# A change to a kernel

A Trainium2 kernel in Tile. Each change is traced through the code before it is run; then its result is given, and at the end why.

## The inputs

From the reference program:

~~~python
D_MODEL = 1024
BATCH = 1
SEQ = 2048
DEPTH = 1
DEC_BATCH = 1
DEC_SEQ = 32
PAST_LEN = 2048
CHUNK = 64
PAST_CHUNKS = 8
BAND = PAST_CHUNKS * CHUNK
W_LRU = D_MODEL // 2
LRU_BLOCKS = 8
LRU_BLOCK = W_LRU // LRU_BLOCKS
CONV_W = 4
RG_C = 8.0
HEAD_DIM = 64
W_ATT = D_MODEL // 2
N_HEADS = W_ATT // HEAD_DIM
MAX_REL = 256
PLE_DIM = 256
EPS = 1e-6
NEG = -1e30
IN_WIDTH = 2 * W_LRU + 4 * W_ATT
SPLITS = [W_LRU, 2 * W_LRU, 2 * W_LRU + W_ATT, 2 * W_LRU + 2 * W_ATT, 2 * W_LRU + 3 * W_ATT]
kernel_name = 'hybrid_rglru_chunkband_stream_step'
_drawn_inputs = setup_inputs
def setup_inputs(seed: int = 0) -> dict:
    key = jax.random.key(seed)
    ks = jax.random.split(key, 32)
    nrm = lambda k, s, sc: jax.random.normal(k, s, jnp.float32) * sc
    keep_s = min(BAND, PAST_LEN)
    u = jax.random.uniform(ks[20], (DEPTH, W_LRU), jnp.float32, 0.9, 0.999) ** (1.0 / RG_C)
    return {
        'x_prompt': nrm(ks[0], (BATCH, SEQ, D_MODEL), 1.0),
        'x_sample': nrm(ks[1], (DEC_BATCH, DEC_SEQ, D_MODEL), 1.0),
        'p_prompt': nrm(ks[2], (DEPTH, BATCH, SEQ, PLE_DIM), 1.0),
        'p_sample': nrm(ks[3], (DEPTH, DEC_BATCH, DEC_SEQ, PLE_DIM), 1.0),
        'cache_k': nrm(ks[4], (DEPTH, DEC_BATCH, keep_s, N_HEADS, HEAD_DIM), 1.0),
        'cache_v': nrm(ks[5], (DEPTH, DEC_BATCH, keep_s, N_HEADS, HEAD_DIM), 1.0),
        'state_conv': nrm(ks[6], (DEPTH, DEC_BATCH, CONV_W - 1, W_LRU), 1.0),
        'state_lru': nrm(ks[7], (DEPTH, DEC_BATCH, W_LRU), 0.5),
        'norm_g': 1.0 + nrm(ks[8], (DEPTH, D_MODEL), 0.01),
        'w_in': nrm(ks[9], (DEPTH, D_MODEL, IN_WIDTH), D_MODEL ** -0.5),
        'conv_w': nrm(ks[10], (DEPTH, CONV_W, W_LRU), CONV_W ** -0.5),
        'conv_b': nrm(ks[11], (DEPTH, W_LRU), 0.01),
        'gate_a_w': nrm(ks[12], (DEPTH, LRU_BLOCKS, LRU_BLOCK, LRU_BLOCK), LRU_BLOCK ** -0.5),
        'gate_a_b': nrm(ks[13], (DEPTH, W_LRU), 0.01),
        'gate_x_w': nrm(ks[14], (DEPTH, LRU_BLOCKS, LRU_BLOCK, LRU_BLOCK), LRU_BLOCK ** -0.5),
        'gate_x_b': nrm(ks[15], (DEPTH, W_LRU), 0.01),
        'lru_lambda': jnp.log(u / (1.0 - u)),
        'q_norm_g': 1.0 + nrm(ks[16], (DEPTH, HEAD_DIM), 0.01),
        'k_norm_g': 1.0 + nrm(ks[17], (DEPTH, HEAD_DIM), 0.01),
        'rel_bias': nrm(ks[18], (DEPTH, 2 * MAX_REL + 1, N_HEADS), 0.1),
        'w_out': nrm(ks[19], (DEPTH, W_LRU + W_ATT, D_MODEL), (W_LRU + W_ATT) ** -0.5),
        'ple_norm_g': 1.0 + nrm(ks[21], (DEPTH, D_MODEL), 0.01),
        'w_ple_gate': nrm(ks[22], (DEPTH, D_MODEL, D_MODEL), D_MODEL ** -0.5),
        'w_ple_proj': nrm(ks[23], (DEPTH, PLE_DIM, D_MODEL), PLE_DIM ** -0.5),
    }
def setup_inputs(seed=0):
    import zlib
    import numpy as np
    out = dict(_drawn_inputs(seed))
    spreads = {}
    factors = {'cache_k': 2.861,
     'norm_g': 5.959,
     'gate_a_b': 53.511,
     'gate_x_b': 34.258,
     'q_norm_g': 8.0,
     'k_norm_g': 5.711,
     'rel_bias': 8.0,
     'ple_norm_g': 64.0,
     'conv_b': 6.633}
    for name, (base, spread) in spreads.items():
        noise = np.random.default_rng([zlib.crc32(name.encode()), seed]).standard_normal(out[name].shape)
        drawn = base * np.exp(spread * noise) if base else spread * noise
        out[name] = __import__('jax').numpy.asarray(drawn.astype(out[name].dtype))
    for name, factor in factors.items():
        out[name] = (out[name] * factor).astype(out[name].dtype)
    return out
~~~

## The kernel

This version passes the check below. Parts that the changes do not touch are left out, as marked.

~~~python
import math
from contextlib import ExitStack, nullcontext
import concourse.bass as bass
import concourse.tile as tile
from concourse import mybir
from concourse._compat import with_exitstack
F32 = mybir.dt.float32
F16 = mybir.dt.float16
BF16 = mybir.dt.bfloat16
U32 = mybir.dt.uint32
AF = mybir.ActivationFunctionType
OP = mybir.AluOpType
AX = mybir.AxisListType
PSUM = bass.MemoryType.PSUM
DRAM = bass.MemoryType.DRAM
D = 1024
SEQ = 2048
NS = 32
NT = SEQ // 128
CW = 256
NCH = SEQ // CW
H = 8
HD = 64
# ... lines 24 to 26 left out
SAMPLE = -1
LAG, SP = 5, 3
# ... lines 29 to 36 left out
):
    nc = tc.nc
    def pool(name, bufs=1, space=None, stack=ctx, side="left"):
        kw = dict(name=name, bufs=bufs)
        if space is not DRAM:
            kw["side"] = side
        if space is not None:
            kw["space"] = space
        if space is not DRAM:
            kw["reuse_waits"] = "tile"
        return stack.enter_context(tc.tile_pool(**kw))
    cp = pool("const")
    dp = pool("dram", space=DRAM)
    sm = pool("small", bufs=2)
# ... lines 51 to 59 left out
    def floor2(dst, src):
        nc.vector.tensor_scalar(dst, src, 1e-30, None, op0=OP.max)
        nc.vector.tensor_scalar(dst.bitcast(U32), dst.bitcast(U32), EXPMASK, None, op0=OP.bitwise_and)
    ident, ones = cp.tile([128, 128], BF16, name="ident"), cp.tile([128, 128], BF16, name="ones")
# ... lines 64 to 79 stand in the diff
        nc.gpsimd.tensor_tensor(dst, dst, pw[:R, :n], op=OP.pow)
    def absmax(dst, src):
        nc.vector.tensor_reduce(dst, src, axis=AX.X if len(src.shape) == 2 else AX.XY, op=OP.max,
                                apply_absolute_value=True)
# ... lines 84 to 90 left out
    scP, nscP, iscP, ratS, sS, mbS, mgq = (c1(f"s{j}") for j in range(7))
    gkq0, gkqP, gkS = (c1(f"gkq{j}", HD) for j in range(3))
    gqS = gkq0
    xT_s = cp.tile([128, 16, NS], F16, name="xT_s")
    hl_s = cp.tile([128, 2, 4, NS], F16, name="hl_s")
    def rows(i):
        return NS if i == SAMPLE else 128
# ... lines 98 to 109 stand in the diff
    we_d = dp.tile([128, 2, 2, 2, 512], F16, name="wed")
    def w_max(absums, after=None):
        m = sm.tile([128, 1], F32, tag="m", name="m")
        nc.vector.tensor_reduce(m, absums, axis=AX.X, op=OP.max)
        ma = sm.tile([128, 1], F32, tag="ma", name="ma")
        all_max(ma, m, after)
        return ma
    def w_factors(ma, gcol, gsrc, u, u_mul):
        mul = 2.0 ** 14
        if gcol is not None:
            nc.vector.tensor_scalar(ma, ma, gb[:, gcol:gcol + 1], None, op0=OP.mult)
            mul = 2.0 ** 13
        r = sm.tile([128, 1], F32, tag="r", name="r")
        nc.vector.reciprocal(r, ma)
        nc.vector.tensor_scalar(u, ma, u_mul / mul, None, op0=OP.mult)
        sg = sm.tile([128, 8], F32, tag="sg", name="sg")
        if gcol is not None:
# ... lines 127 to 130 left out
    def split(hi, lo, src, s, hi_eng="pool"):
# ... lines 132 to 137 left out
        nc.vector.scalar_tensor_tensor(lo, src, s, hi, op0=OP.mult, op1=OP.subtract)
    def T(tag, shape, dtype, bufs, p):
        return p.tile(shape, dtype, tag=tag, name=tag, bufs=bufs)
    def bc(v, R, n=HD):
# ... lines 142 to 146 left out
    def products(ps, R, l, r, first, last):
        for j, (a, e) in enumerate(((0, 0), (0, 1), (1, 0))):
            if R == NS:
                m = nc.tensor.matmul(ps[j * NS:(j + 1) * NS], lhsT=l(a), rhs=r(e), start=first, stop=last)
            else:
                m = nc.tensor.matmul(ps[:R], lhsT=l(a), rhs=r(e), start=first and j == 0, stop=last and j == 2)
        return m
    def sum3(z, ps):
        nc.scalar.activation(z[:NS], ps[:NS], AF.Copy)
        for j in range(1, 3):
            nc.vector.tensor_tensor(z[:NS], ps[j * NS:(j + 1) * NS], z[:NS], op=OP.add)
    esr, esp, esl, es0 = ExitStack(), ExitStack(), ExitStack(), ExitStack()
    wp = pool("wbig", bufs=4, side="right")
    xtp = pool("xt", stack=esr, side="right")
    pv = pool("pv", stack=esr, side="right")
    pr = pool("pr", stack=esp, side="right")
    wlp = pool("wlp", stack=esl)
    lc = pool("lc", stack=esl)
# ... lines 165 to 173 stand in the diff
        all_max(gb[:, j:j + 1], gmax[:, j:j + 1])
    def Tp(tag, shape, dtype=F32, bufs=1):
        return (pv if tag in ("t512", "vTo", "ga") else pr).tile(shape, dtype, tag=tag, name=tag, bufs=bufs)
    xraw, xTa, xT = {}, {}, {}
# ... lines 178 to 181 left out
    def prep_x(i):
        R, x = rows(i), xraw.pop(i)
        xn = Tp("xn", [128, 2, D], F16)
        ssq = sm.tile([128, 1], F32, tag="ssq", name="ssq")
        nc.scalar.activation(xn[:R, 0], x[:R], AF.Square, scale=2.0 ** -8, accum_out=ssq[:R])
        rs = sm.tile([128, 1], F32, tag="rs", name="rs")
# ... lines 188 to 201 left out
    def load_w_in(b, sts):
        c0 = 1024 + b * 512 if b < 4 else (b - 4) * 512
# ... lines 204 to 207 left out
    def prep_w_in(b, sts):
# ... lines 209 to 212 left out
        with tc.high_priority():
            ma = w_max(a)
# ... lines 215 to 219 left out
    pj, last_mm = {}, []
    def proj(i, b):
        R = rows(i)
        ps = ps_p.tile([128, 512], F32, tag="p", name="psp")
        for k in range(8):
            m = products(ps, R, lambda a: xTa[i][:, a * 8 + k, :R], lambda e: wA[b][:, k, e], k == 0, k == 7)
        last_mm[:] = [m]
        if i == SAMPLE:
            z = Tp("t512", [128, 512], F32, 2)
            sum3(z, ps)
            ps = z
        pj[i, b] = ps
        POST[b](i)
    def head_norm(ps, R, mul, add):
        sq = Tp("t512", [128, 512], F32, 2)
        nc.scalar.activation(sq[:R], ps[:R], AF.Square)
        ssq = sm.tile([128, H], F32, tag="ssqh", name="ssqh")
        nc.vector.tensor_reduce(ssq[:R], heads(sq, R), axis=AX.X, op=OP.add)
        f = sm.tile([128, H], F32, tag="fh", name="fh")
        rstd(f[:R], ssq[:R], mul, add[:R], H)
        return f
    def post_k(i):
        R, ps = rows(i), pj.pop((i, 1))
        f = head_norm(ps, R, 2.0 ** -6, e_k)
        kf = Tp("t512", [128, 512], F32, 2)
        nc.vector.tensor_tensor(heads(kf, R), heads(ps, R), bc(f[:R], R), op=OP.mult)
        if i == SAMPLE or i >= NT - 4:
            ko = Tp("t512", [128, 512], F32, 2)
            nc.gpsimd.tensor_tensor(heads(ko, R), heads(kf, R), gain(gk_b, R), op=OP.mult)
            nc.sync.dma_start(out_sk if i == SAMPLE else out_pk[(i - NT + 4) * 128:(i - NT + 5) * 128, :], ko[:R])
        nc.gpsimd.tensor_tensor(heads(kf, R), heads(kf, R), gain(gkS if i == SAMPLE else gkqP, R), op=OP.mult)
        kN = Tp("kN", [128, H, 2, HD], F16)
        nc.scalar.activation(kN[:R, :, 0], heads(kf, R), AF.Copy)
# ... lines 253 to 259 stand in the diff
        qf = Tp("t512", [128, 512], F32, 2)
        nc.vector.tensor_tensor(heads(qf, R), heads(ps, R), bc(f[:R], R), op=OP.mult)
        if i == SAMPLE:
            nc.gpsimd.tensor_tensor(heads(qf, R), heads(qf, R), gain(gqS, R), op=OP.mult)
        qN = Tp("qN", [128, 2, 512], F16)
        nc.scalar.activation(qN[:R, 0], qf[:R], AF.Copy)
        nc.gpsimd.tensor_tensor(qN[:R, 1], qf[:R], qN[:R, 0], op=OP.subtract)
        t = Tp("qTo", [128, 8, 128], F16, 1)
        nc.sync.dma_start_transpose(out=t[:, :, :R], in_=qN[:R].rearrange("p a b -> p (a b)"))
        nc.sync.dma_start(q_d[i], t[:, :, :R])
    def post_v(i):
        R, ps = rows(i), pj.pop((i, 2))
        t = Tp("vTo", [128, 2, 512], F16, 2)
        nc.scalar.activation(t[:R, 0], ps[:R], AF.Copy, scale=2.0 ** -20)
        nc.vector.scalar_tensor_tensor(t[:R, 1], ps[:R], 2.0 ** -20, t[:R, 0], op0=OP.mult, op1=OP.subtract)
        if i == SAMPLE or i >= NT - 4:
# ... lines 276 to 282 stand in the diff
        nc.scalar.activation(sg[:R], ps[:R], AF.Sigmoid, scale=u_g[:R])
        t = Tp("ga", [128, 512], F32, 1)
        nc.vector.scalar_tensor_tensor(t[:R], ps[:R], u_g[:R], sg[:R], op0=OP.mult, op1=OP.mult)
        nc.sync.dma_start(ga_d[i], t[:R])
    POST = {0: post_q, 1: post_k, 2: post_v, 3: post_g}
    def stg_tile():
        return T("stg", [128, 2, 512], F32, 3, pr)
    def background():
        def load(src):
            st = stg_tile()
            nc.sync.dma_start(st, src)
            return st
        def cache(src, j):
            return src[0, 0, j * 256:(j + 1) * 256].rearrange("(t p) h d -> p t (h d)", p=128)
        def bound(src):
            m = sm.tile([128, 2], F32, tag="ckm", name="ckm")
            for j in range(2):
                st = load(cache(src, j))
                yield
# ... lines 302 to 308 stand in the diff
        absmax(mgq, gk_b)
        nc.vector.scalar_tensor_tensor(m, mgq, 8.0, m, op0=OP.mult, op1=OP.max)
        floor2(mbS, m)
        nc.vector.reciprocal(sS, mbS)
# ... lines 313 to 316 left out
        nc.vector.tensor_scalar(ratS, mbS, 2.0 ** -28, iscP, op0=OP.mult, op1=OP.mult)
# ... lines 318 to 320 left out
        for j in range(2):
            st = load(cache(cache_k, j))
            yield
            for d in range(2):
                src = st[:, d].rearrange("p (h d) -> p h d", h=H)
                kN = Tp("kN", [128, H, 2, HD], F16)
                nc.scalar.activation(kN[:, :, 0], src, AF.Copy, scale=sS)
# ... lines 328 to 334 stand in the diff
        nc.vector.tensor_copy(mbV, m)
        nc.vector.reciprocal(sV, mbV)
        nc.vector.tensor_scalar(sV, sV, 2.0 ** 14, None, op0=OP.mult)
        nc.vector.reciprocal(ratC, u_v)
        nc.vector.tensor_scalar(ratC, ratC, mbV, 2.0 ** -34, op0=OP.mult, op1=OP.mult)
        for j in range(2):
            st = load(cache(cache_v, j))
            yield
# ... lines 343 to 350 stand in the diff
        jobs = [(u_out[n], None, 0, 1.0, block(w_out[0], wo_d[n], n)) for n in range(2)]
        jobs += [(u_pg[n], 1, PG, 2.0 ** -11, block(w_ple_gate[0], wg_d[n], n)) for n in range(2)]
        jobs.append((u_pe, None, 0, 0.5, [(w_ple_proj[0, :, n * 512:(n + 1) * 512], we_d[:, n], 0) for n in range(2)]))
        for u, gcol, gsrc, um, parts in jobs:
            a = sm.tile([128, 4], F32, tag="absT", name="absT")
            def get(src):
                return load(src.rearrange("(k p) n -> p k n", p=128))
            nxt = get(parts[0][0])
            for j in range(len(parts)):
                st = nxt
                nxt = get(parts[(j + 1) % len(parts)][0])
# ... lines 362 to 369 stand in the diff
                if j + 1 < len(parts):
                    nxt = get(parts[j + 1][0])
                yield
                for k in range(2):
                    hl = Tp("hlA", [128, 2, 512], F16, 2)
                    s = sg[:, k0 + k:k0 + k + 1] if gcol is not None else sg[:, 0:1]
                    split(hl[:, 0], hl[:, 1], st[:, k], s)
                    nc.sync.dma_start(dst[:, k], hl)
    lt = []
    def TL(tag, shape, dtype=F32, bufs=1):
        return lt[0].tile(shape, dtype, tag=tag, name=tag, bufs=bufs)
    def TC(name, shape, dtype=F32):
        return lc.tile(shape, dtype, name=name)
    gw, gwl = (TC(n, [128, 2, 4, 128], F16) for n in ("gw", "gwl"))
    sx, bxs, cl, bnd, ug = TC("sx", [128, 4]), TC("bxs", [128, 4]), TC("cl", [128, 4]), TC("bnd", [128, 2, 4]), TC("ug", [128, 1])
    small = TC("small", [128, 32])
    def lru_factors():
        g4 = stg_tile()
# ... lines 388 to 414 left out
        gm = sm.tile([128, 1], F32, tag="mm", name="gm")
# ... lines 416 to 444 left out
    def l_proj(c, g):
        n = width(c)
        pt = ps_x.tile([128, 2, CW], F32, tag="x", name="psx")
        for j in range(2):
            i = 0
            for k in range(8):
                for a, e in ((0, 0), (0, 1), (1, 0)):
                    if c == SAMPLE:
                        rhs, o = xT_s[:, e * 8 + k], pt[:, j, :n]
                    else:
                        rhs = xT[c][:, :, e * 8 + k, :]
                        o = pt[:, j].rearrange("p (a b) -> p a b", a=2)
                    m = nc.tensor.matmul(o, lhsT=wl[j][:, k, a, g * 128:(g + 1) * 128], rhs=rhs, start=i == 0, stop=i == 23)
                    i += 1
        last_mm[:] = [m]
        if g == 0:
            b = "s" if c == SAMPLE else ""
            C[c] = {k: TL(k + b, [128, 4, n if b else CW], F32, nb) for k, nb in (("i4", 1 if b else 2), ("sl4", 1 if b else 2))}
        xl = TL("xl", [128, CW + 3])
        if c == 0:
            nc.vector.memset(xl[:, 0:3], 0.0)
        elif c == SAMPLE:
            nc.vector.tensor_copy(xl[:, 0:3], col[:, SCV + 3 * g:SCV + 3 * g + 3])
        else:
            nc.vector.tensor_copy(xl[:, 0:3], hist[g])
        nc.scalar.activation(xl[:, 3:3 + n], pt[:, 0, :n], AF.Copy, scale=u_xl)
        z = C[c]["sl4"][:, g, :n]
        nc.vector.tensor_scalar(z, pt[:, 1, :n], u_gl, None, op0=OP.mult)
        hb = small[:, (16 if c == SAMPLE else 0) + 3 * g:][:, :3] if c in (SAMPLE, NCH - 1) else \
            sm.tile([128, 3], F32, tag=f"hist{g}", name=f"hist{g}")
        nc.vector.tensor_copy(hb, xl[:, n:n + 3])
        if c != SAMPLE:
            hist[g] = hb
        xc = C[c]["i4"][:, g, :n]
        nc.gpsimd.tensor_scalar(xc, xl[:, 0:n], col[:, CWT + g:CWT + g + 1], col[:, CB + g:CB + g + 1],
                                op0=OP.mult, op1=OP.add)
        for k in range(1, 4):
            nc.vector.scalar_tensor_tensor(xc, xl[:, k:k + n], col[:, CWT + 4 * k + g:CWT + 4 * k + g + 1],
                                           xc, op0=OP.mult, op1=OP.add)
    def l_split(c, g):
        n = width(c)
        xc = C[c]["i4"][:, g, :n]
        X = TL("X", [128, 2, CW], F16, 2)
# ... lines 488 to 493 left out
    def l_gates(c, g):
        n = width(c)
        if g == 0:
            b = "s" if c == SAMPLE else ""
            for k in ("r4", "th4", "sq4"):
                C[c][k] = TL(k + b, [128, 4, n if b else CW])
        r, xc, i = (C[c][k][:, g, :n] for k in ("r4", "i4", "th4"))
        l_split(c, g)
        X = xs_l.pop((c, g))
        pt = ps_g.tile([128, 2, CW], F32, tag="g", name="psg")
        with tc.issue_after(last_mm[0].ins):
            for o in range(2):
                for w in (gw, gwl):
                    nc.tensor.matmul(pt[:, o, :n], lhsT=w[:, o, g], rhs=X[:, o, :n], start=w is gw, stop=w is gwl)
        for o in range(2):
            q, w = slice(o * 64, o * 64 + 64), slice((1 - o) * 64, (2 - o) * 64)
            nc.scalar.activation(r[q], pt[q, o, :n], AF.Sigmoid, scale=ug[q], bias=col[q, BA + g:BA + g + 1])
            nc.scalar.activation(i[q], pt[w, o, :n], AF.Sigmoid, scale=ug[w], bias=bxs[w, g:g + 1])
        nc.gpsimd.tensor_tensor(xc, i, xc, op=OP.mult)
    def l_tail(c):
# ... lines 514 to 533 left out
        nc.vector.tensor_tensor(z, t["i4"][:, :, :n], z, op=OP.mult)
        t["mm"] = sm.tile([128, 1], F32, tag="mm", name="mm")
        absmax(t["mm"], z)
# ... lines 537 to 543 stand in the diff
        if c == SAMPLE:
            split(hl_s[:, 0], hl_s[:, 1], m, s)
            return
        hl = TL("hl", [128, 2, 2, 4, 128], F16)
        m = m.rearrange("p g (t w) -> p t g w", t=2)
        for j in range(2):
# ... lines 550 to 562 stand in the diff
    def run(*gens):
        for g in gens:
            for _ in g:
                pass
    def staging():
        return [T("stw", [128, 2, 512], F32, 8, st0) for _ in range(4)]
# ... lines 569 to 575 left out
    nc.sync.dma_start(gq_b, bass.AP(tensor=gains.tensor, offset=gains.offset, ap=[[0, 128], [1, HD]]))
    nc.sync.dma_start(gk_b, bass.AP(tensor=gains.tensor, offset=gains.offset + HD, ap=[[0, 128], [1, HD]]))
    with tc.issue_after(prep_x(0).ins):
# ... lines 579 to 585 left out
    ext_d = dp.tile([H, 511], F32, name="ext_d")
# ... lines 587 to 616 left out
    proj(0, 2)
    proj(2, 0)
    prep_x(3)
    prep_w_in(4, stg[4])
    proj(1, 2)
    proj(2, 2)
# ... lines 623 to 625 left out
    proj(3, 1)
    lru_factors()
    es_lt = es0.pop_all()
    proj(3, 0)
    prep_w_in(3, stg[3])
    es_lt.close()
    lt.append(pool("lt", stack=esl))
    ls = l_steps(0)
    for i, b in ((3, 2), (0, 3), (1, 3), (2, 3), (3, 3)):
# ... lines 635 to 640 stand in the diff
            load_x(2 * c)
        elif n == 4:
            prep_x(2 * c)
# ... lines 644 to 649 left out
    prep_x(5)
    lss = l_steps(SAMPLE)
    for c in range(2, NCH - 2):
# ... lines 653 to 683 stand in the diff
        pass
    load_x(2 * c + 2)
# ... lines 686 to 706 stand in the diff
    def load_w(src, name):
        t = wp.tile([128, 8, 2, 512], F16, tag="w", name=name)
# ... lines 709 to 726 stand in the diff
    ao = pool("ao")
# ... lines 728 to 743 stand in the diff
            if i == SAMPLE:
                for e in range(2):
                    nc.sync.dma_start(t[r * 64:(r + 1) * 64, e, :, :NS], q_d[i][e * 64:(e + 1) * 64])
            else:
                nc.sync.dma_start(t[r * 64:(r + 1) * 64], q_d[i].rearrange("(e d) j n -> d e j n", e=2))
        qT[i] = t
# ... lines 750 to 779 stand in the diff
        return [tuple(u + p + 2 * j for j in range(m)) for u in range(0, H, 2 * m) for p in range(2)]
    def unit_parts(i, u):
        hs, W = unit_heads(i)[u], 128 * (min(i, 4) + 1)
        if i == SAMPLE:
            return [(h, NS, slice(j * NS, (j + 1) * NS), 0) for j, h in enumerate(hs)], 512 + NS, 640
        return [(h, 128, slice(0, 128), j * W) for j, h in enumerate(hs)], W, W * len(hs)
    def u_scores(i, u):
        ks = keys_of(i)
        ps = ps_s.tile([128, 640], F32, tag="s", name="pss")
# ... lines 789 to 799 stand in the diff
        if i == SAMPLE:
            S = biasS[u]
            nc.vector.scalar_tensor_tensor(S[:, :W], ps[:, :W], ratS, S[:, :W], op0=OP.mult, op1=OP.add)
            nc.vector.tensor_reduce(mx, S[:, :W], axis=AX.X, op=OP.max)
        else:
            S = T("S", [128, 640], F32, 3, ch)
            for j, (h, _, _, c0) in enumerate(parts):
                nc.vector.tensor_tensor_reduce(out=S[:, c0:c0 + W], in0=ps[:, c0:c0 + W], in1=bias[:, h, 640 - W:],
                                               op0=OP.add, op1=OP.max, scale=1.0, scalar=-3e38, accum_out=mx[:, j:j + 1])
        nb = sm.tile([128, m], F32, tag=f"nb{m}", name="nb", bufs=3)
        nc.vector.tensor_scalar(nb, mx, nscP, LN1024, op0=OP.mult, op1=OP.add)
        for j in range(m):
            e, c0 = (u, 0) if i == SAMPLE else parts[j][0::3]
            nc.scalar.activation(S[:, c0:c0 + W], S[:, c0:c0 + W], AF.Exp, bias=nb[:, j:j + 1], scale=scP,
                                 accum_out=sums[i][:, e:e + 1])
        units[i, u] = S
    def u_split(i, u):
        P = units[i, u]
        parts, W, WP = unit_parts(i, u)
        W = W if i == SAMPLE else WP
        hl = T("Phl", [128, 1280], F16, 3, ch)
        v = hl[:, :2 * WP].rearrange("p (a b) -> p a b", a=2)
        if W < WP:
            nc.gpsimd.memset(v[:, :, W:], 0.0)
        if u % 2:
            nc.gpsimd.tensor_scalar(v[:, 0, :W], P[:, :W], 1.0, 1.0, op0=OP.mult, op1=OP.mult)
        else:
            nc.scalar.activation(v[:, 0, :W], P[:, :W], AF.Copy)
        nc.vector.tensor_tensor(v[:, 1, :W], P[:, :W], v[:, 0, :W], op=OP.subtract)
        t = T("PT", [128, 10, 128], F16, 4, ch)
        nc.sync.dma_start_transpose(out=t[:, :WP // 64], in_=hl[:, :2 * WP])
        units[i, u] = t
    def u_pv(i, u):
        t, ks = units.pop((i, u)), keys_of(i)
        nk = len(ks)
        parts, _, WP = unit_parts(i, u)
# ... lines 836 to 844 stand in the diff
                for m, (a, e) in enumerate(((0, 0), (0, 1), (1, 0))):
                    for h, _, rw, c0 in together:
                        o0 = (u if i == SAMPLE else h) * HD
                        nc.tensor.matmul(o[rw, o0:o0 + HD], lhsT=t[:n, a * (WP // 128) + c0 // 128 + j, rw],
                                         rhs=v[:n, e, h * HD:h * HD + HD], start=first and m == 0, stop=last and m == 2)
    def halves(src, R, mb, tag, W, p, bufs):
        m = sm.tile([128, 1], F32, tag="hm", name="hm")
        absmax(m[:R], src[:R])
        floor2(mb[:R], m[:R])
        r = sm.tile([128, 1], F32, tag="hr", name="hr")
        nc.vector.reciprocal(r[:R], mb[:R])
        nc.vector.tensor_scalar(r[:R], r[:R], 2.0 ** 14, None, op0=OP.mult)
        n = T(f"{tag}n", [128, 2 * W], F16, 1, p)
        split(n[:R, :W], n[:R, W:], src[:R], r[:R])
        t = T(f"{tag}T", [128, W // 64, 128], F16, bufs, p)
        nc.sync.dma_start_transpose(out=t[:, :, :R], in_=n[:R])
        return t
    S = {}
    def a_out(i):
        R, o = rows(i), acc.pop(i)
# ... lines 865 to 870 left out
            nc.vector.scalar_tensor_tensor(a2, acc.pop("cache")[:, :2 * HD], ratC, a2, op0=OP.mult, op1=OP.add)
# ... lines 872 to 880 left out
        mb = sm.tile([128, 1], F32, tag="amb", name="amb", bufs=4)
        S[i] = {"A": halves(at_, R, mb, "A", 512, ao, 2), "mb": mb}
    def o_load(i):
        R, s = rows(i), S.setdefault(("o", i), {})
        h = T("h", [128, D], F32, 3, ot)
        p = T("p", [128, 256], F32, 1, ot)
        nc.sync.dma_start(h[:R], x_sample[0] if i == SAMPLE else x_prompt[0, i * 128:(i + 1) * 128, :])
        nc.sync.dma_start(p[:R], p_sample[0, 0] if i == SAMPLE else p_prompt[0, 0, i * 128:(i + 1) * 128, :])
        if i == SAMPLE:
            s["L"] = hl_s
        else:
            s["L"] = T("L", [128, 2, 4, 128], F16, 2, ot)
            nc.sync.dma_start(s["L"], hl_d[i])
        s["h"] = h
        mb = sm.tile([128, 1], F32, tag="pmb", name="pmb")
        s["pT"] = halves(p, R, mb, "p", 256, ot, 2)
        cP = sm.tile([128, 1], F32, tag="cP", name="cP", bufs=3)
        nc.vector.tensor_scalar(cP[:R], mb[:R], u_pe[:R], 2.0 ** -14, op0=OP.mult, op1=OP.mult)
        s["cP"] = cP
    def o_out(i):
        R, s = rows(i), S["o", i]
# ... lines 902 to 904 left out
        nc.vector.tensor_scalar(cA[:R, 0], cAf[:R], s["mb"][:R], None, op0=OP.mult)
        nc.vector.tensor_scalar(cA[:R, 1], cLf[:R], mbL[:R, lc_:lc_ + 1], None, op0=OP.mult)
        h, L = s["h"], s["L"]
        for j in (1, 0):
            for half in range(2):
# ... lines 910 to 915 left out
                if i == SAMPLE:
                    z = T("gt", [128, 512], F32, 3, ot)
# ... lines 918 to 920 left out
                if half == 1 and j == 0:
                    hn = T("hn", [128, 2, D], F16, 1, ot)
                    ssq = sm.tile([128, 1], F32, tag="ssq", name="ssq")
                    nc.scalar.activation(hn[:R, 0], h[:R], AF.Square, scale=2.0 ** -8, accum_out=ssq[:R])
                    rs = sm.tile([128, 1], F32, tag="rs", name="rs")
                    rstd(rs[:R], ssq[:R], 2.0 ** -14, EPS * 2.0 ** -20)
                    split(hn[:R, 0], hn[:R, 1], h[:R], rs[:R], "act")
                    hT = T("hT", [128, 16, 128], F16, 2, ot)
                    nc.sync.dma_start_transpose(out=hT[:, :, :R], in_=hn[:R].rearrange("p a b -> p (a b)"))
                    s["hT"] = hT
# ... lines 931 to 945 stand in the diff
            gt, z = (T("gt", [128, 512], F32, 3, ot)[:, :W] for _ in range(2))
            if i == SAMPLE:
                sum3(gt, pg)
                sum3(z, pp)
                pg, pp = gt, z
            nc.scalar.activation(gt[:R], pg[:R, :W], AF.Tanh, scale=u_pg[half][:R])
            nc.scalar.activation(z[:R], pp[:R, :W], AF.Copy, scale=s["cP"][:R])
# ... lines 953 to 967 stand in the diff
                    o_load(order[n + 1])
            next(o, None)
            prev = o_gate(i)
# ... lines 971 to 989 stand in the diff
            sums[i] = sm.tile([128, H], F32, tag="sums", name="sums")
        u_scores(i, u)
        if prev_u is not None:
            u_split(*prev_u)
# ... lines 994 to 1012 stand in the diff
                next(fl)
                used[0] += 1
# ... lines 1015 to 1021 stand in the diff
                load_kv(i + 1)
    u_split(*prev_u)
# ... lines 1024 to 1029 stand in the diff
    import numpy as np
    def cols(a, n):
        return np.ascontiguousarray(np.asarray(a).reshape(n, -1, 128).transpose(2, 0, 1).reshape(128, -1))
    a = {k: np.ascontiguousarray(inputs[k]) for k in (
# ... lines 1034 to 1036 left out
    a['cols'] = np.ascontiguousarray(np.concatenate([
        cols(inputs['norm_g'], 1), cols(inputs['ple_norm_g'], 1), cols(inputs['conv_w'], 4),
        cols(inputs['conv_b'], 1), cols(inputs['gate_a_b'], 1), cols(inputs['gate_x_b'], 1),
        cols(inputs['lru_lambda'], 1), sc, cols(inputs['state_lru'], 1)], axis=1))
    a['gains'] = np.ascontiguousarray(np.stack([np.asarray(inputs['q_norm_g'])[0], np.asarray(inputs['k_norm_g'])[0]]))
    a['rel_bias'] = np.ascontiguousarray(np.asarray(inputs['rel_bias'])[0].T)
    return a
_OUTS = [(1, 2048, 1024), (1, 32, 1024), (512, 512), (512, 512), (32, 512), (32, 512), (128, 32)]
def kernel(**inputs):
# ... lines 1046 to 1052 left out
    for name, a in _layout(inputs).items():
        arrays[f"in_{name}_dram"] = a
        args.append(nc.dram_tensor(f"in_{name}_dram", a.shape, _mybir.dt.from_np(a.dtype), kind="ExternalInput").ap())
    for i, shape in enumerate(_OUTS):
        args.append(nc.dram_tensor(f"out_{i}_dram", shape, _mybir.dt.float32, kind="ExternalOutput").ap())
# ... lines 1058 to 1060 left out
    yp, ys, pk, pv, sk, sv, small = (r.results[0][f"out_{i}_dram"] for i in range(len(_OUTS)))
# ... lines 1062 to 1067 left out
~~~

## The check

Each version is built for the chip and then run in the instruction-level simulator with its race detector on. The run must end, and the outputs must be finite and agree with the reference within bounds. A version can fail by a data race, a semaphore race, a deadlock, NaN or inf, wrong values, a read of memory that it has not written, or a refusal by the build. The simulator fills memory that was never written with NaN and refuses most reads of bytes that still belong to an earlier tile. Tile gives a tile its slot at its first write; tiles of one tag take their slots in the order in which the code first writes them, while other ready work may be reordered; a deadlock over slots is found when the kernel is built. The race detector takes semaphore waits and drains, with what follows from them, as order. Queue order serves between TensorE's matmuls and transposes, except in the row-tile case below; on another engine it does not order a compute instruction's write after an earlier compute instruction's read, whatever the distance. It also counts as data races, when nothing orders them, two engines on one PSUM bank and 32-partition quadrant, reads included; two matmuls from different row tiles of one tiling mode into one bank and quadrant; and two Pool instructions in which different Q7 cores both read or both write the same 16 partitions, the cores being counted from each operand's start partition. A wait on an engine's compute instruction covers its earlier compute instructions. Most reads of SBUF or PSUM bytes last written under another tensor's name are refused, padding included.

## Change 1, to the kernel above

~~~diff
--- before.py
+++ after.py
@@ -64,16 +64,15 @@
     nc.vector.memset(ones, 1.0)
     nc.gpsimd.affine_select(out=ident, in_=ones, compare_op=OP.is_equal, fill=0.0, base=0, pattern=[[-1, 128]],
                             channel_multiplier=1)
-    psum_of = []
-    def all_max(dst, src, after=None, ring=0):
+    def all_max(dst, src, after=None):
         p2 = sm.tile([128, 1], F32, tag="p2", name="p2")
         floor2(p2, src)
         dg = sm.tile([128, 128], BF16, tag="dg", name="dg", bufs=1)
         nc.vector.tensor_scalar(dg, ident, p2, None, op0=OP.mult)
-        ps = psum_of[ring]()
+        ps = ps_m.tile([128, 128], F32, tag="m", name="psm")
         with tc.issue_after(after.ins) if after else nullcontext():
-            nc.tensor.matmul(ps[:, :128], lhsT=ones, rhs=dg, start=True, stop=True)
-        nc.vector.tensor_reduce(dst, ps[:, :128], axis=AX.X, op=OP.max)
+            nc.tensor.matmul(ps, lhsT=ones, rhs=dg, start=True, stop=True)
+        nc.vector.tensor_reduce(dst, ps, axis=AX.X, op=OP.max)
     def rstd(dst, ssq, mul, add, n=1):
         R = dst.shape[0]
         nc.gpsimd.tensor_scalar(dst, ssq, mul, add, op0=OP.mult, op1=OP.add)
@@ -98,12 +97,11 @@
     def spool(name, shape, dtype, sample):
         return [dp.tile(shape, dtype, name=f"{name}{t}") for t in range(NT)] + [dp.tile(sample, dtype, name=f"{name}s")]
     q_d = spool("qd", [128, 8, 128], F16, [128, 8, NS])
-    k_d = spool("kd", [128, H, 128], F16, [128, H, NS])
-    v_d = spool("vd", [128, 2, 512], F16, [NS, 2, 512])
+    kv_d = spool("kvd", [128, 2, 1024], F16, [128, 2, 1024])
     ga_d = spool("gad", [128, 512], F32, [NS, 512])
     hl_d = [dp.tile([128, 2, 4, 128], F16, name=f"hld{t}") for t in range(NT)]
-    kc_d = [dp.tile([128, H, 128], F16, name=f"kcd{j}") for j in range(4)]
-    vc_d = [dp.tile([128, 2, 512], F16, name=f"vcd{j}") for j in range(4)]
+    kc_d = [dp.tile([128, 2, 1024], F16, name=f"kcd{j}") for j in range(4)]
+    bias_d = dp.tile([128, H, 640], F32, name="biasd")
     att_s = dp.tile([NS, 512], F32, name="attds")
     wo_d = [dp.tile([128, 8, 2, 512], F16, name=f"wod{j}") for j in range(2)]
     wg_d = [dp.tile([128, 8, 2, 512], F16, name=f"wgd{j}") for j in range(2)]
@@ -165,9 +163,8 @@
     st0 = pool("st0", stack=es0)
     ps_p = pool("ps_p", bufs=3, space=PSUM, stack=esr, side="right")
     ps_x = pool("ps_x", bufs=3, space=PSUM, stack=esl)
-    ps_g = pool("ps_g", bufs=2, space=PSUM, stack=esl)
-    psum_of.append(lambda: ps_p.tile([128, 512], F32, tag="p", name="psm"))
-    psum_of.append(lambda: ps_x.tile([128, 2, CW], F32, tag="x", name="psm").rearrange("p a b -> p (a b)"))
+    ps_g = pool("ps_g", bufs=1, space=PSUM, stack=esl)
+    ps_m = pool("ps_m", bufs=1, space=PSUM, stack=esl)
     absmax(gmax[:, 0:1], col[:, G:G + 8])
     absmax(gmax[:, 1:2], col[:, PG:PG + 8])
     for j in range(2):
@@ -253,7 +250,7 @@
         nc.vector.tensor_tensor(kN[:R, :, 1], heads(kf, R), kN[:R, :, 0], op=OP.subtract)
         t = Tp("kTo", [128, H, 128], F16, 1)
         nc.sync.dma_start_transpose(out=t[:, :, :R], in_=kN[:R].rearrange("p a b d -> p (a b d)"))
-        nc.sync.dma_start(k_d[i], t[:, :, :R])
+        nc.sync.dma_start(kv_d[i][:, 0, :H * R].rearrange("p (h n) -> p h n", h=H), t[:, :, :R])
     def post_q(i):
         R, ps = rows(i), pj.pop((i, 0))
         f = head_norm(ps, R, 2.0 ** -30, e_q)
@@ -276,7 +273,7 @@
             vo = Tp("t512", [128, 512], F32, 2)
             nc.scalar.activation(vo[:R], ps[:R], AF.Copy, scale=u_v[:R])
             nc.sync.dma_start(out_sv if i == SAMPLE else out_pv[(i - NT + 4) * 128:(i - NT + 5) * 128, :], vo[:R])
-        nc.sync.dma_start(v_d[i], t[:R])
+        nc.sync.dma_start(kv_d[i][:R, 1], t[:R].rearrange("p a b -> p (a b)"))
     def post_g(i):
         R, ps = rows(i), pj.pop((i, 3))
         sg = Tp("t512", [128, 512], F32, 2)
@@ -302,7 +299,8 @@
                 absmax(m[:, j:j + 1], st)
             nc.vector.tensor_tensor(m[:, 0:1], m[:, 0:1], m[:, 1:2], op=OP.max)
             a = sm.tile([128, 1], F32, tag="cka", name="cka")
-            yield
+            for _ in range(4):
+                yield
             all_max(a, m[:, 0:1], last_mm[0])
             return a
         m = yield from bound(cache_k)
@@ -328,7 +326,7 @@
                 nc.vector.scalar_tensor_tensor(kN[:, :, 1], src, sS, kN[:, :, 0], op0=OP.mult, op1=OP.subtract)
                 t = Tp("kTo", [128, H, 128], F16, 1)
                 nc.sync.dma_start_transpose(out=t, in_=kN.rearrange("p a b d -> p (a b d)"))
-                nc.sync.dma_start(kc_d[2 * j + d], t)
+                nc.sync.dma_start(kc_d[2 * j + d][:, 0], t.rearrange("p a b -> p (a b)"))
                 yield
         m = yield from bound(cache_v)
         mbV, sV = c1("mbV"), c1("sV")
@@ -343,8 +341,18 @@
             for d in range(2):
                 t = Tp("vTo", [128, 2, 512], F16, 2)
                 split(t[:, 0], t[:, 1], st[:, d], sV)
-                nc.sync.dma_start(vc_d[2 * j + d], t)
+                nc.sync.dma_start(kc_d[2 * j + d][:, 1], t.rearrange("p a b -> p (a b)"))
                 yield
+        for h in range(H):
+            bq = stg_tile().rearrange("p a b -> p (a b)")[:, :384]
+            nc.sync.dma_start(bq, bass.AP(tensor=ext_d.tensor, offset=ext_d.offset + 511 * h, ap=[[1, 128], [1, 384]]))
+            yield
+            b = stg_tile().rearrange("p a b -> p (a b)")[:, :640]
+            nc.gpsimd.tensor_scalar(b[:, 256:], bq[:, ::-1], iscP, 1.0, op0=OP.mult, op1=OP.mult)
+            nc.scalar.activation(b[:, 0:256], b[:, 256:257].to_broadcast([128, 256]), AF.Copy)
+            nc.gpsimd.memset(b[0:64, 576:640], -1e30)
+            nc.gpsimd.memset(b[64:128, 0:64], -1e30)
+            nc.sync.dma_start(bias_d[:, h], b)
         def block(src, dst, n):
             c = slice(n * 512, n * 512 + 512)
             return [(src[k * 256:(k + 1) * 256, c], dst[:, 2 * k:2 * k + 2], 2 * k) for k in range(4)]
@@ -362,8 +370,10 @@
                 yield
                 junk = Tp("hlA", [128, D], BF16, 2)
                 nc.scalar.activation(junk, st.rearrange("p a b -> p (a b)"), AF.Abs, accum_out=a[:, j:j + 1])
+            for _ in range(4):
+                yield
+            ma = w_max(a[:, :len(parts)], last_mm[0])
             yield
-            ma = w_max(a[:, :len(parts)], last_mm[0])
             sg = w_factors(ma, gcol, gsrc, u, um)
             for j, (_, dst, k0) in enumerate(parts):
                 st = nxt
@@ -537,7 +547,7 @@
     def l_halves(c):
         n, t = width(c), C.pop(c)
         m, mb = t["sl4"][:, :, :n], mbL[:, c % (NCH + 1):][:, :1]
-        all_max(mb, t["mm"], last_mm[0], 1)
+        all_max(mb, t["mm"], last_mm[0])
         s = sm.tile([128, 1], F32, tag="ms", name="ms")
         nc.vector.reciprocal(s, mb)
         nc.vector.tensor_scalar(s, s, 2.0 ** 14, None, op0=OP.mult)
@@ -550,13 +560,16 @@
             split(hl[:, j, 0], hl[:, j, 1], m[:, j], s)
             nc.sync.dma_start(hl_d[2 * c + j], hl[:, j])
     def l_steps(c):
-        for g in range(4):
-            l_proj(c, g)
+        for g in range(5):
+            if g < 4:
+                l_proj(c, g)
             yield
-            l_gates(c, g)
+            if g:
+                l_gates(c, g - 1)
             yield
+        yield
         l_tail(c)
-        for _ in range(5):
+        for _ in range(7):
             yield
         l_halves(c)
         yield
@@ -635,6 +648,7 @@
         next(ls)
         proj(i, b)
         next(ls)
+    lp = None
     bg = background()
     def x_pair(n, c):
         if n == 1:
@@ -653,31 +667,33 @@
         steps = [(i, b) for i in (2 * c, 2 * c + 1) for b in (1, 0, 2, 3)]
         lp, ls = ls, l_steps(c - 1)
         for n, (i, b) in enumerate(steps):
-            if c == 2:
-                next(lp, None)
             next(ls, None)
             proj(i, b)
             next(ls, None)
+            next(lp, None)
+            if c == 2:
+                next(lp, None)
             next(bg, None)
-            if n % 2:
-                next(bg, None)
+            next(bg, None)
             if c == SP and n == 0:
                 load_x(SAMPLE)
                 prep_x(SAMPLE)
-            if c == SP and 3 <= n < 7:
-                proj(SAMPLE, (1, 0, 2, 3)[n - 3])
+            if c == SP and 4 <= n < 8:
+                proj(SAMPLE, (1, 0, 2, 3)[n - 4])
             if c == SP + 1:
                 next(lss, None)
                 next(lss, None)
             x_pair(n, c + 1)
     c = NCH - 2
-    ls = l_steps(c - 1)
-    for n, (i, b) in enumerate(((12, 1), (12, 0), (13, 1), (13, 0))):
-        next(ls)
-        proj(i, b)
-        next(ls)
-        next(bg, None)
-        next(lss, None)
+    def dense(lp, ls, steps):
+        for t in steps:
+            next(ls, None)
+            if t is not None:
+                proj(*t)
+            next(ls, None)
+            next(lp, None)
+    lp, ls = ls, l_steps(c - 1)
+    dense(lp, ls, ((12, 1), (12, 0), (13, 1), (13, 0)))
     for _ in bg:
         pass
     for _ in lss:
@@ -686,21 +702,20 @@
     prep_x(2 * c + 2)
     load_x(2 * c + 3)
     prep_x(2 * c + 3)
+    for g in (lp, ls):
+        next(g, None)
+        next(g, None)
     lp, ls = ls, l_steps(c)
-    for i, b in ((12, 2), (None, 0), (13, 2), (14, 1)):
-        next(ls)
-        next(lp, None)
-        if i is not None:
-            proj(i, b)
-        next(ls)
-        next(lp, None)
-    lp, ls = ls, l_steps(c + 1)
-    for i, b in ((14, 0), (15, 1), (15, 0), (14, 2)):
-        next(ls)
-        next(lp, None)
-        proj(i, b)
-        next(ls)
-        next(lp, None)
+    dense(lp, ls, ((12, 2), None, (13, 2), None, (14, 1)))
+    lp2, lp, ls = lp, ls, l_steps(c + 1)
+    next(lp)
+    next(lp)
+    dense(lp2, ls, (None, (14, 0), None, (15, 1), None))
+    run(lp2)
+    next(ls)
+    next(ls)
+    proj(15, 0)
+    run(lp)
     for j in range(2):
         nc.vector.tensor_scalar(cAf[:, j:j + 1], u_v, u_out[j], 2.0 ** 6, op0=OP.mult, op1=OP.mult)
         nc.vector.tensor_scalar(cLf[:, j:j + 1], u_out[j], 2.0 ** -14, None, op0=OP.mult)
@@ -709,18 +724,13 @@
         for k in range(0, 8, 2):
             nc.sync.dma_start(t[:, k:k + 2], src[:, k:k + 2])
         return t
-    wO = {"o0": load_w(wo_d[0], "o0")}
     esp.close()
-    next(ls)
+    proj(14, 2)
     proj(15, 2)
-    next(ls)
-    proj(12, 3)
-    wO["o1"] = load_w(wo_d[1], "o1")
-    for _ in ls:
-        pass
+    run(ls)
     nc.sync.dma_start(out_small, small)
     esl.close()
-    rest = [(13, 3), (14, 3), (15, 3)]
+    rest = [(12, 3), (13, 3), (14, 3), (15, 3)]
     bp = pool("bias")
     at = pool("at")
     ch = pool("ch")
@@ -728,16 +738,19 @@
     ps_s = pool("ps_s", bufs=2, space=PSUM)
     ps_o = pool("ps_o", bufs=1, space=PSUM)
     units, acc, sums = {}, {}, {}
-    kT, vT, qT, sgT = {}, {}, {}, {}
+    kv, qT, sgT = {}, {}, {}
     def load_kv(key):
+        t = kv[key] = T("kv", [128, 2, 1024], F16, 6, at)
+        src = kc_d[key[1]] if isinstance(key, tuple) else kv_d[key]
         if key == SAMPLE:
-            k, v = T("kTs", [128, H, NS], F16, 1, at), T("vTs", [NS, 2, 512], F16, 1, at)
+            nc.sync.dma_start(t[:, 0, :H * NS], src[:, 0, :H * NS])
+            nc.sync.dma_start(t[:NS, 1], src[:NS, 1])
         else:
-            k, v = T("kT", [128, H, 128], F16, 6, at), T("vT", [128, 2, 512], F16, 6, at)
-        sk, sv = (kc_d[key[1]], vc_d[key[1]]) if isinstance(key, tuple) else (k_d[key], v_d[key])
-        nc.sync.dma_start(k, sk)
-        nc.sync.dma_start(v, sv)
-        kT[key], vT[key] = k, v
+            nc.sync.dma_start(t, src)
+    def k_of(key):
+        return kv[key][:, 0, :H * (NS if key == SAMPLE else 128)].rearrange("p (h n) -> p h n", h=H)
+    def v_of(key):
+        return kv[key][:, 1].rearrange("p (e n) -> p e n", e=2)
     def load_q(i):
         t = T("qT", [128, 2, 8, 128], F16, 2, at)
         for r in range(2):
@@ -750,30 +763,21 @@
     def load_sg(i):
         sgT[i] = T("ga", [128, 512], F32, 1, ao)
         nc.sync.dma_start(sgT[i][:rows(i)], ga_d[i])
-    for j in range(4):
-        load_kv(("c", j))
-    load_kv(SAMPLE)
-    load_q(SAMPLE)
     bias = T("bias", [128, H, 640], F32, 1, bp)
-    for h in range(H):
-        bq = T("S", [128, 640], F32, 3, ch)[:, :384]
-        nc.sync.dma_start(bq, bass.AP(tensor=ext_d.tensor, offset=ext_d.offset + 511 * h,
-                                      ap=[[1, 128], [1, 384]]))
-        nc.gpsimd.tensor_scalar(bias[:, h, 256:], bq[:, ::-1], iscP, 1.0, op0=OP.mult, op1=OP.mult)
-    nc.vector.tensor_copy(bias[:, :, 0:256], bias[:, :, 256:257].to_broadcast([128, H, 256]))
-    nc.gpsimd.memset(bias[0:64, :, 576:640], -1e30)
-    nc.gpsimd.memset(bias[64:128, :, 0:64], -1e30)
-    for i in range(2):
-        load_kv(i)
     load_q(0)
+    load_kv(0)
+    for h in range(0, H, 2):
+        nc.sync.dma_start(bias[:, h:h + 2], bias_d[:, h:h + 2])
+    load_kv(1)
+    wO = {"o0": load_w(wo_d[0], "o0")}
     def keys_of(i):
         if i == SAMPLE:
-            return [(kT["c", j], vT["c", j], 128) for j in range(4)] + [(kT[SAMPLE], vT[SAMPLE], NS)]
-        return [(kT[j], vT[j], 128) for j in range(max(0, i - 4), i + 1)]
+            return [(("c", j), 128) for j in range(4)] + [(SAMPLE, NS)]
+        return [(j, 128) for j in range(max(0, i - 4), i + 1)]
     def s_bias(u):
         S = T("S", [128, 640], F32, 3, ch)
         for j in range(4):
-            nc.sync.dma_start(S[j * NS:(j + 1) * NS, :512 + NS], bias[:NS, 2 * j + u, :512 + NS])
+            nc.sync.dma_start(S[j * NS:(j + 1) * NS, :512 + NS], bias_d[:NS, 2 * j + u, :512 + NS])
         return S
     def unit_heads(i):
         m = {SAMPLE: 4, 1: 2}.get(i, 1)
@@ -789,11 +793,12 @@
         q = qT[i]
         parts, W, WP = unit_parts(i, u)
         for together in [parts] if i == SAMPLE else [[p] for p in parts]:
-            for j, (k, _, n) in enumerate(ks):
+            for j, (key, n) in enumerate(ks):
+                k = k_of(key)
                 for a in range(2):
                     for h, R, rw, c0 in together:
                         c = slice(c0 + j * 128, c0 + j * 128 + n)
-                        nc.tensor.matmul(ps[rw, c], lhsT=q[:, h % 2, a * 4 + h // 2, :R], rhs=k[:, h, :n],
+                        last_mm[0] = nc.tensor.matmul(ps[rw, c], lhsT=q[:, h % 2, a * 4 + h // 2, :R], rhs=k[:, h, :n],
                                          start=a == 0, stop=a == 1)
         m = 1 if i == SAMPLE else len(parts)
         mx = sm.tile([128, m], F32, tag=f"mx{m}", name="mx", bufs=3)
@@ -836,9 +841,10 @@
         if u == 0:
             acc[i] = ps_o.tile([128, 512], F32, tag="o", name="pso")
             if i == SAMPLE:
-                acc["cache"] = psum_of[0]()
+                acc["cache"] = ps.tile([128, 512], F32, tag="o", name="psc")
         for together in [parts] if i == SAMPLE else [[p] for p in parts]:
-            for j, (_, v, n) in enumerate(ks):
+            for j, (key, n) in enumerate(ks):
+                v = v_of(key)
                 o = acc["cache"] if i == SAMPLE and j < 4 else acc[i]
                 first = j == 0 or (i == SAMPLE and j == 4)
                 last = j == nk - 1 or (i == SAMPLE and j == 3)
@@ -931,15 +937,15 @@
                 yield
     def o_gate(i):
         R, s = rows(i), S.pop(("o", i))
-        end = i == NT - 1
-        for c0, W in ((0, 512), (512, 256), (768, 256)) if end else ((0, 512), (512, 512)):
+        end = i == SAMPLE
+        for c0, W in ((0, 512), (512, 512)):
             half, c, o = c0 // 512, slice(c0, c0 + W), slice(c0 % 512, c0 % 512 + W)
             pg = ps.tile([128, 512], F32, tag="o", name="psg")
             pp = ps.tile([128, 512], F32, tag="o", name="pse")
             w = wO[f"g{half}"]
             for k in range(8):
                 products(pg[:, :W], R, lambda a: s["hT"][:, a * 8 + k, :R], lambda e: w[:, k, e, o], k == 0, k == 7)
-                if k == 3 and W == 512:
+                if k == 3:
                     yield
             for k in range(2):
                 products(pp[:, :W], R, lambda a: s["pT"][:, a * 2 + k, :R], lambda e: wE[:, half, k, e, o], k == 0, k == 1)
@@ -953,15 +959,14 @@
             nc.vector.scalar_tensor_tensor(gt[:R], gt[:R], 1.0, z[:R], op0=OP.add, op1=OP.mult)
             (nc.vector if end else nc.gpsimd).tensor_tensor(gt[:R], gt[:R], s["h"][:R, c], op=OP.add)
             nc.sync.dma_start(y_sample[0, :, c] if i == SAMPLE else y_prompt[0, i * 128:(i + 1) * 128, c], gt[:R])
-            if not (end and c0 == 512):
-                yield
-    order = [SAMPLE] + list(range(NT))
+            yield
+    order = list(range(NT)) + [SAMPLE]
     done, used = [], [0]
     def fill():
         prev = iter(())
         for n, i in enumerate(order):
             o = o_out(i)
-            for which in (0, 1, 0, 1, 0, 1, 0, 1):
+            for which in (0, 0, 1, 0, 1, 0, 1, 1):
                 next(prev if which else o, None)
                 yield
                 if which == 0 and n + 1 < len(order) and S["o", i].get("hT") is None and not S.get(("o", order[n + 1])):
@@ -971,19 +976,17 @@
         while next(prev, 0) != 0:
             yield
         yield
-    slots = [(i, u) for i in order for u in range(len(unit_heads(i)))]
+    slots = [(i, u) for i in range(NT) for u in range(len(unit_heads(i)))]
     pv_q, prev_u, fl = [], None, None
-    sums[SAMPLE] = sm.tile([128, H], F32, tag="sums", name="sums")
     def flush_pv(n):
         i, u = pv_q.pop(0)
         u_pv(i, u)
         if u + 1 == len(unit_heads(i)):
             a_out(i)
             done.append(n)
-            if i + 1 < NT:
-                load_sg(order[order.index(i) + 1])
-    biasS = [s_bias(u) for u in range(2)]
-    load_sg(SAMPLE)
+            if i != SAMPLE:
+                load_sg(order[i + 1])
+    load_sg(0)
     for n, (i, u) in enumerate(slots):
         nu = len(unit_heads(i))
         if u == 0:
@@ -994,19 +997,21 @@
             pv_q.append(prev_u)
         prev_u = (i, u)
         if rest:
-            if n % 3 == 1:
-                proj(*rest.pop(0))
+            if n % 2:
+                with tc.issue_after(last_mm[0].ins):
+                    proj(*rest.pop(0))
+            if n == 3:
+                wO["o1"] = load_w(wo_d[1], "o1")
         elif fl is None:
-            if SAMPLE in S:
-                esr.close()
-                wgp, ot = pool("wgp", side="right"), pool("ot", side="right")
-                ps = pool("ps", bufs=3, space=PSUM, side="right")
-                o_load(SAMPLE)
-                for j in range(2):
-                    wO[f"g{j}"] = load_w(wg_d[j], f"g{j}")
-                wE = wgp.tile([128, 2, 2, 2, 512], F16, name="wE")
-                nc.sync.dma_start(wE, we_d)
-                fl = fill()
+            esr.close()
+            wgp, ot = pool("wgp", side="right"), pool("ot", side="right")
+            ps = pool("ps", bufs=3, space=PSUM, side="right")
+            o_load(0)
+            wO["g0"] = load_w(wg_d[0], "g0")
+            wO["g1"] = load_w(wg_d[1], "g1")
+            wE = wgp.tile([128, 2, 2, 2, 512], F16, name="wE")
+            nc.sync.dma_start(wE, we_d)
+            fl = fill()
         else:
             ready = 8 * sum(1 for m in done if n - m >= 3) - used[0]
             for _ in range(min(ready, 2 if ready > 8 else 1)):
@@ -1015,7 +1020,7 @@
         if len(pv_q) >= LAG:
             with tc.high_priority(offset=0):
                 flush_pv(n)
-        if i != SAMPLE and i + 1 < NT:
+        if i + 1 < NT:
             if u == nu // 2:
                 load_q(i + 1)
             if u == nu - 2 and i >= 1:
@@ -1024,6 +1029,22 @@
     pv_q.append(prev_u)
     while pv_q:
         flush_pv(len(slots))
+    load_q(SAMPLE)
+    for j in range(4):
+        load_kv(("c", j))
+    load_kv(SAMPLE)
+    biasS = [s_bias(u) for u in range(2)]
+    sums[SAMPLE] = sm.tile([128, H], F32, tag="sums", name="sums")
+    for _ in range(4):
+        next(fl)
+    for u in range(2):
+        u_scores(SAMPLE, u)
+        u_split(SAMPLE, u)
+        pv_q.append((SAMPLE, u))
+    for _ in range(4):
+        next(fl)
+    while pv_q:
+        flush_pv(0)
     for _ in fl:
         pass
 def _layout(inputs):
~~~

### Trace

1. Hunks in order.
 - `all_max` loses `ring`/`psum_of` and takes `ps_m` tag "m".
 - `k_d`/`v_d` merge into `kv_d`, `vc_d` merges into `kc_d`, and `bias_d` is new DRAM.
 - `ps_g` drops to one buffer and `ps_m` is added.
 - `post_k`, `post_v` and the cache writers change destination.
 - `background` gets more yields and builds the bias through "stg".
 - `l_steps` delays gates by one group. The chunk loops, `dense` and the tail order change.
 - "kv" (6 slots) replaces kT/vT. SAMPLE moves last, and `acc["cache"]` moves to `ps`.
 - `u_scores` records `last_mm`. The `fill` order and o0/o1 loads change.

2. PSUM banks. First phase: `ps_p` 3, `ps_x` 3, `ps_g` 1, `ps_m` 1, in all 8. After `esl.close()`: `ps_p` 3, `ps_o` 1, and `ps_s` two tiles of 2560 bytes, two banks each, so 4; total 8. After `esr.close()`, `ps` takes the three. The last printed `all_max` call is in `run(ls)`, before `esl.close()`. The space fits the eight banks that the Trainium skill's PSUM page gives.

3. Are the merged layouts equal? For a full tile, `kv_d[i][:, 0, :1024]` is viewed (h n) with n = 128, and `k_of` uses the same view. For SAMPLE, 256 columns with n = 32 are written and read, and `v` uses rows `:NS` only. `load_kv(SAMPLE)` copies exactly those pieces, and the matmuls slice `:n` with n = 32. No unwritten byte is read.

4. "kv" slots: for tile i the window is i-4..i plus the prefetch i+1, six. After the loop five SAMPLE keys replace old tiles, whose readers all come earlier in the code. Bytes per partition are 6 × 4096, below the former 12 × 2048 plus two extra tiles.

5. Bias in `background`. `bq` is written by DMA. `tensor_scalar(b[:, 256:], bq[:, ::-1], iscP, ...)` fills 256..639, then ACT fills 0..255 from column 256, then two memsets, then the DMA to `bias_d[:, h]`. All 640 columns are written. `iscP` is consumed earlier in the same generator (`ratS`). The writing of `ext_d` lies in left-out lines before `bg` runs. `bq` and `b` use two of three "stg" slots per trip, released by the Pool read and the store.

6. Do Pool cores collide on `b`? `memset(b[64:128, 0:64])` starts at partition 64, so its core 0 writes 64..79 where core 4 of `tensor_scalar` wrote. The memset overwrites bytes that ACT wrote, so it waits for ACT, and ACT reads column 256 and so waited for `tensor_scalar`. That chain orders the pair. `memset(b[0:64, 576:640])` has the same cores as `tensor_scalar`. Later Pool work on other tiles, such as `post_k`'s gain multiply, is not ordered after the memset by any printed line. It touches other bytes. If the detector counts partitions regardless of bytes and nothing else orders the two, this would be a race. The old kernel's `bias[64:128, :, 0:64]` memset was likewise followed by the Pool memset of a fresh "Phl" tile, which needs no result of it, and that version passes. This lowers the suspicion without closing it.

7. `l_steps` by next count: proj at 1, 3, 5, 7; gates at 4, 6, 8, 10; `l_tail` at 12; `l_halves` at 19. In the loop, `ls` gets 16 per trip and as `lp` reaches 19 at n = 2. Two chunks are alive, matching the two buffers of "i4" and "sl4". For c = 2, `l_steps(0)` has had 10; two extra nexts at n = 0 reach the tail before chunk 1's gates at n = 1.

8. First transition. `l_steps(5)` has 8 + 2 = 10. In the next `dense`, step 2 runs chunk 6's next 4 (gates 0, writing "r4", one buffer) before chunk 5's next 12, the tail that reads the old "r4". Deadlock? The new sigmoid waits for a slot, holding the one `ps_g` bank. The printed part of chunk 5's tail needs neither; it is other ready work and can be scheduled ahead. Lines 514 to 533 are left out. No cycle is visible.

9. Second transition: `l_steps(5)` stands at 15 when `l_proj(7, 0)` wants a third "sl4" with two buffers. Its `z` waits for `l_halves(5)`, which comes at next 19, in step 4. By then `l_proj(7, 3)` wants a fourth `ps_x` bank of three, blocked by that `z`. In `l_halves(5)` the matmul follows `last_mm[0]`. Step 4 is (15, 1), so `last_mm` is `proj(15, 1)`'s matmul, on `ps_p`, not the blocked `l_proj(7, 3)`. `proj(15, 1)` needs no "sl4". The ring therefore opens: `proj(15, 1)`, `all_max`, the split, release. Had the step been None there would have been a cycle.

10. Remaining halves: chunk 6 follows `proj(15, 0)`, chunk 7 `proj(15, 2)`. Chunk 6's tail runs by the two `next(lp)` before chunk 7's gates. `esp.close()` now precedes `proj(14, 2)` and `proj(15, 2)`, whose `post_v` uses "vTo" and "t512", both in `pv`.

11. Weights: "o0" loads after blocks 0, 1 and 2 are finished, "o1" at n = 3 while `rest` still holds three. `rest` empties at n = 7, and n = 8 closes `esr` and loads g0, g1. In `issue_after(last_mm[0].ins)` the projection waits for scores that do not depend on it.

12. `fill` with SAMPLE last: at most 15 tiles are done within the loop, so `used` is at most 120; eight further nexts reach at most 128, the last yield of tile 15. `o_out(SAMPLE)` starts only in the final drain, after `a_out(SAMPLE)`. `load_sg(order[i + 1])` gives SAMPLE for i = 15.

13. `acc["cache"]` takes one of three "o" slots while `fill` is suspended. A suspended `o_gate` may hold `pg` and `o_out` perhaps one more; the third slot serves the cache, and its reader `a_out` needs no further slot of `ps`. `s_bias` reads `bias_d[:NS, 2 * j + u, :544]`, which was written in step 5, and 128 rows are covered by four blocks of 32.

14. Weighing: no certain fault found. The riskiest new access is the third "sl4" tile, closed by `last_mm[:] = [m]` in `proj(15, 1)`. Next come the hidden lines of `l_tail` (deadlock) and the Pool memset at partition 64 (race). The forecast is a pass, with those two as the likelier failures.

Verdict before the run: it passes the check (chance of passing: 66 in 100).

### Result

The version passed the check. It also gave the right result on a Trainium2 chip.

## Why change 1 passed

A near version produced NaN or inf:

~~~text
NonfiniteError: kvds_137 has 98304 nan elements, 75%
~~~

From that version to this one:

~~~diff
--- before.py
+++ after.py
@@ -251,5 +251,5 @@
         t = Tp("kTo", [128, H, 128], F16, 1)
         nc.sync.dma_start_transpose(out=t[:, :, :R], in_=kN[:R].rearrange("p a b d -> p (a b d)"))
-        nc.sync.dma_start(kv_d[i][:, 0].rearrange("p (h n) -> p h n", h=H)[:, :, :R], t[:, :, :R])
+        nc.sync.dma_start(kv_d[i][:, 0, :H * R].rearrange("p (h n) -> p h n", h=H), t[:, :, :R])
     def post_q(i):
         R, ps = rows(i), pj.pop((i, 0))
@@ -744,10 +744,10 @@
         src = kc_d[key[1]] if isinstance(key, tuple) else kv_d[key]
         if key == SAMPLE:
-            nc.sync.dma_start(t[:, 0], src[:, 0])
+            nc.sync.dma_start(t[:, 0, :H * NS], src[:, 0, :H * NS])
             nc.sync.dma_start(t[:NS, 1], src[:NS, 1])
         else:
             nc.sync.dma_start(t, src)
     def k_of(key):
-        return kv[key][:, 0].rearrange("p (h n) -> p h n", h=H)
+        return kv[key][:, 0, :H * (NS if key == SAMPLE else 128)].rearrange("p (h n) -> p h n", h=H)
     def v_of(key):
         return kv[key][:, 1].rearrange("p (e n) -> p e n", e=2)
~~~

The easiest place to break was the new shared buffer for the SAMPLE keys. `kv_d` gives SAMPLE the full shape `[128, 2, 1024]`, but `post_k` has only H * NS = 8 * 32 = 256 key columns to store. This version packs them into `[:, 0, :H * R]`, and `load_kv` copies only `src[:, 0, :H * NS]`, so every byte loaded was written. `k_of` uses the same packed view.

The near version wrote `[:, :, :R]` in a view of stride 128 and loaded all of `src[:, 0]`. That source has 128 * 1024 = 131072 elements, of which 128 * 8 * 32 = 32768 were written. The other 98304, 75%, are exactly the message's count in `kvds_137`. The matmuls slice `k[:, h, :n]` with n = 32 and would not have used them; the copy itself was the fault. The rule comes from the check: memory never written holds NaN. The message names no instruction, but the count fits the key copy. The value half reads only `src[:NS, 1]`, which `post_v` fills.

The trace in hindsight. The forecast was right. Step 3 decided it: 256 columns written and read, in one view. Step 11 is false in "`rest` still holds three": `rest` starts with four, n = 1 and n = 3 each pop one, and the pop at n = 3 stands before the load of "o1", so two remain. Steps 8 and 13 rested partly on left-out lines of `l_tail`, `o_out` and `a_out`. The pass settles that the build finds no slot cycle over "r4", "sl4" or "o". It also settles step 6 for the checker: the memset at partition 64 is still in the passing version and no race was reported.

To carry over. When a smaller tile moves into a DRAM buffer shaped for full tiles, count the elements written against those each DMA copies out, since the copy meets the unwritten padding even if no matmul uses it.
